# A change to a kernel

A Trainium2 kernel in raw Bass. Each change is traced through the code before it is run; then its result is given, and at the end why.

## The inputs

From the reference program:

~~~python
D_MODEL = 1024
BATCH = 1
SEQ = 256
DEPTH = 2
CTX_LEN = 256
GRID_W = 64
HEAD_DIM = 64
AXIS_DIM = HEAD_DIM // 2
ATTN_WIDTH = D_MODEL // 2
N_Q_HEADS = ATTN_WIDTH // HEAD_DIM
N_KV_HEADS = N_Q_HEADS // 4
KV_WIDTH = N_KV_HEADS * HEAD_DIM
FOURIER_WIDTH = D_MODEL // 4
FOURIER_GROUP = 64
N_FOURIER_GROUPS = FOURIER_WIDTH // FOURIER_GROUP
GMLP_WIDTH = D_MODEL // 4
GMLP_HEAD = 64
N_GMLP_HEADS = GMLP_WIDTH // GMLP_HEAD
CHUNK = 128
Q_BLOCK = 128
MIX_WIDTH = ATTN_WIDTH + FOURIER_WIDTH + GMLP_WIDTH
IN_WIDTH = ATTN_WIDTH + 2 * KV_WIDTH + FOURIER_WIDTH + 2 * GMLP_WIDTH
SPLITS = [ATTN_WIDTH, ATTN_WIDTH + KV_WIDTH, ATTN_WIDTH + 2 * KV_WIDTH,
          ATTN_WIDTH + 2 * KV_WIDTH + FOURIER_WIDTH,
          ATTN_WIDTH + 2 * KV_WIDTH + FOURIER_WIDTH + GMLP_WIDTH]
D_FF = 4 * D_MODEL
ROPE_THETA = 10000.0
EPS = 1e-6
MOBA_HEADS = 4
DIFF_HEADS = 4
DSA_HEADS = 4
DIFF_V_DIM = 2 * HEAD_DIM
IDX_HEADS = 8
IDX_DIM = 64
MOBA_BLOCK = 256
MOBA_TOPK = 3
def setup_inputs(seed=0):
    out = dict(first_inputs(seed))
    for name, value in second_inputs(seed + 1).items():
        if name != "x":
            out[name + "_2"] = value
    return out
def setup_inputs(seed=0):
    import zlib
    import numpy as np
    out = dict(_drawn_inputs(seed))
    spreads = {}
    factors = {'norm1_g': 5.821,
     'norm2_g': 3.144,
     'q_norm_g': 8.0,
     'k_norm_g': 8.0,
     'gmlp_v_g': 8.0,
     'b_spatial': 8.0,
     'q_norm_g_2': 11.096,
     'k_norm_g_2': 10.555,
     'diff_lambda_2': 3.998,
     'diff_subln_g_2': 8.0,
     'ffn_norm_g_2': 7.93}
    for name, (base, spread) in spreads.items():
        noise = np.random.default_rng([zlib.crc32(name.encode()), seed]).standard_normal(out[name].shape)
        drawn = base * np.exp(spread * noise) if base else spread * noise
        out[name] = __import__('jax').numpy.asarray(drawn.astype(out[name].dtype))
    for name, factor in factors.items():
        out[name] = (out[name] * factor).astype(out[name].dtype)
    return out
~~~

## The kernel

This version passes the check below. Parts that the changes do not touch are left out, as marked.

~~~python
from contextlib import ExitStack
import numpy as np
import concourse.bass as bass
from concourse import mybir
F32 = mybir.dt.float32
F32R = mybir.dt.float32r
BF16 = mybir.dt.bfloat16
ALU = mybir.AluOpType
ACT = mybir.ActivationFunctionType
AX = mybir.AxisListType
P = 128
D = 1024
KT = D // P
NT = 256
TT = NT // P
DH = 64
# ... lines 17 to 20 left out
RAW, SPLIT, LEAD = 8, 5, 4
SPLIT2, MIXES = 6, 6
W = 512
# ... lines 24 to 26 left out
MQ, MK, MV, DQ, DK, DV, SQ, SK, SV, IQ, IK, IW, IN2 = (
# ... lines 28 to 35 left out
def constant_table():
# ... lines 37 to 44 left out
    norm = 1.0 / np.sqrt(NT * DH)
# ... lines 46 to 63 left out
        self.now, self.value, self.slots, self.final, self.first2 = {}, {}, [], False, 10 ** 6
    def again(self):
        self.now, self.slots, self.final = {}, [], True
    def put(self, name, key):
        self.now[name] = self.now.get(name, 0) + 1
        self.value[name, key] = self.now[name]
    def at(self, name, key):
        return self.value[name, key] if self.final else self.value.get((name, key), 1)
def tiles(ap, k):
    return ap.rearrange("p (k n) -> p k n", k=k)
def heads_of(ap):
    return ap.rearrange("p t (h d) -> p t h d", d=DH)
def build(nc, A, consts, out, n):
    top = ExitStack()
    with top:
        def sb(name, shape, dt=F32, stack=top):
# ... lines 80 to 88 left out
        w_hi = sb("w_hi", [P, SPLIT, 1024], F32R)
        const = sb("const", [P, sum(CONSTS.values())])
        cols, at = {}, 0
# ... lines 92 to 151 left out
        with ExitStack() as s:
            gains2 = sb("gains2", [P, DEPTH, 3, 2, DH], F32, s)
            w_hi2 = sb("w_hi2", [P, SPLIT2 - SPLIT, 1024], F32R, s)
            sub_g = sb("sub_g", [P, DEPTH], F32, s)
            with ExitStack() as s2:
                proj2 = sb("proj2", [P, TT, IN2], F32, s2)
# ... lines 158 to 161 left out
                score = sb("score", [P, TT, NT], F32, s2)
# ... lines 163 to 178 left out
        bank = [pair_bank[:, i, :] for i in range(2)]
# ... lines 180 to 183 left out
        multiplied = sem("multiplied")
        tile_full = sem("tile_full")
        drained = sem("drained")
# ... lines 187 to 201 left out
        ada_turned = sem("ada_turned")
# ... lines 203 to 222 left out
        mix_full = sem("mix_full")
        mix_hi = sem("mix_hi")
# ... lines 225 to 250 left out
        stored = sem("stored")
        act_order = sem("act_order")
# ... lines 253 to 264 stand in the diff
                1: [("dft", 0, CTX, 1), ("unit", 0, 4), ("gate", 0, 4, 6, CTX), ("ada", 0, 5, 7)],
                2: [("fmix", 0, CTX), ("head_sq", 0, 5), ("gate", 0, 4, 6, X), ("gate", 0, 5, 7, CTX)],
                3: [("qturn", 0, 4, 5), ("unit", 0, 5), ("gate", 0, 5, 7, X), ("ada", 0, 8, 6)],
                4: [("dft", 0, X, 0), ("gelu_in", 0, CTX), ("turn", 0, 8, 6), ("ada", 0, 9, 7)],
                5: [("dft", 0, X, 1), ("gelu_tanh", 0, CTX), ("turn", 0, 9, 7), ("ada", 0, 6, 6)],
                6: [("qturn", 0, 5, 5), ("gelu_out", 0, CTX), ("turn", 0, 6, 6), ("ada", 0, 7, 7)],
                7: [("fmix", 0, X), ("gelu_norm", 0, CTX), ("turn", 0, 7, 7), ("ada", 1, 2, 6)],
# ... lines 272 to 280 left out
            ("attend", 1): {
# ... lines 282 to 284 left out
                3: [("wsp", 1), ("gelu_norm", 1, X), ("turn", 1, 8, 6), ("ada", 1, 9, 7)],
                4: [("spat", 1, X), ("turn", 1, 9, 7), ("ada", 1, 6, 6)],
                5: [("gmix", 1, X), ("turn", 1, 6, 6), ("ada", 1, 7, 7)],
                6: [("turn", 1, 7, 7)]},
            ("mlp1", 1): {2: [("ada", 1, 10, 7)], 5: [("gate", 1, 10, 7, X)], 8: [("ada", 1, 11, 7)], 11: [("gate", 1, 11, 7, X)]},
        }
# ... lines 291 to 328 stand in the diff
        HALVES = {0: 2, 1: 1}
        def streams_of(l):
# ... lines 331 to 363 left out
        def steps1(l):
            out_ = []
            for s in streams_of(l):
                keys = 2 if s == CTX else 4
                for i in range(NQ1 // 2):
                    for qt in range(TT):
                        c = (2 * s + qt) * P
                        kv = i // 2
                        out_.append(dict(
# ... lines 373 to 377 left out
                            group=2 * streams_of(l).index(s) + i // 2, last=i % 2 == 1 and qt == 1, out=(4, 2 * (i // 2), s * NT)))
# ... lines 379 to 391 left out
        def steps2(l):
            def plain(q, k, v, group, masks, mix):
                made = []
                for qt in range(TT):
                    for i in range(2):
                        e = (qt + 1) * P
                        made.append(dict(
# ... lines 399 to 403 left out
                            group=group, last=i == 1 and qt == 1, out=(7, mix, 0)))
                return made
            diff = []
            for qt in range(TT):
                for h in range(4):
                    e = (qt + 1) * P
                    diff.append(dict(
# ... lines 411 to 415 left out
                        group=qt, last=h == 3, out=(7, None, qt)))
# ... lines 417 to 419 left out
        def units1(l):
# ... lines 421 to 435 left out
                         [proj1[:, 2 * s + t, c + j * P:c + (j + 1) * P] for j in range(2) for t in range(TT)],
                         q_t[:, 2 * i:2 * i + 2, s * NT:(s + 1) * NT], DH ** -0.5, Q1)
# ... lines 438 to 445 stand in the diff
                x = heads_of(proj2[:, :, c:c + nh * DH])
                block = dict(BLOCKS2)[name]
                out_.append(dict(
                    key=("two", l, len(out_)), s=X, n=nh, x=x, c=c - block, block=name,
                    cos=rope[2][0] if g is None else cos_g2[:, g], sin=rope[2][1] if g is None else sin_g2[:, g],
                    dst=[ikdup[:, :, i:i + 1, :] for i in range(2)] if one else [x],
                    turn=[ikdup[:, t].rearrange("p h d -> p (h d)") for t in range(TT)] if one else
                         [proj2[:, t, c + j * P:c + (j + 1) * P] for j in range(2) for t in range(TT)],
                    out=pairs_t[:, p0:p0 + (1 if one else 2), :], scale=DH ** -0.5 if q else None,
                    axes=1, normed=g is not None, sq=head_sq2, a=rope_a2, b=head_sq2, r=len(out_)))
            return out_
        def rows2_bank(j, t):
            return bank[3 + (2 * j + t) % 3]
        def down_bank(key, gs, ch, g):
            if key == "out2":
                return bank[(4, 2, 5, 3)[2 * ch + g - 2]]
            if key == "out1":
                return bank[g if len(gs) == 4 else 2 * ch + g - 2]
            return bank[3 + g if len(gs) == 4 else 1 + 2 * ch + g]
        def norm_bank(m, i):
            return bank[3 + i % 4] if m % 2 else bank[i % 3]
        def scratch_of(u, name):
            return heads_of(tiles(u[name][:, u["r"] % 2, 0:TT * u["n"] * DH], TT))
        LOGITS = ((0, 0, 4), (0, 4, 4), (1, 0, 2), (1, 2, 2), (1, 4, 2), (1, 6, 2))
        BLOCK2 = {name: j for j, (name, _) in enumerate(BLOCKS2)}
        diff_sq = const[:, sum(CONSTS[k] for k in ("ident", "sel_c", "dft_n")):][:, 0:4 * P]
        mix_more = cols["dft_n"].rearrange("p (i t c) -> p i t c", i=2, c=P)
# ... lines 473 to 492 stand in the diff
            def extras(self, stage, l, step):
                for what, *args in FILL.get((stage, l), {}).get(step, ()):
                    if what == "ada":
                        self.ada(*args)
                    elif what == "turn":
# ... lines 498 to 540 left out
            def norm_half(self, l, half): pass
            def split(self, i): pass
# ... lines 543 to 564 left out
            def extras2(self, table, l, step):
                for what, *args in table.get(step, ()):
# ... lines 567 to 576 left out
                    elif what == "drain":
# ... lines 578 to 596 left out
            def first(self, l, r): pass
            def second(self, l, r): pass
            def turn2(self, l, r): pass
            def logits(self, l, g): pass
            def search(self, l, t, rounds): pass
# ... lines 602 to 605 left out
            def score(self, st, j): pass
            def weigh(self, st, j): pass
            def mix(self, st, j): pass
            def tables2(self, l): pass
            def lambdas(self, l): pass
            def index_scale(self, l): pass
# ... lines 612 to 615 left out
        class Sync(Phases):
            def put(self, kind, used, src_of):
                e, r = self.e, self.i % RAW
                if self.i >= RAW:
                    e.wait_ge(multiplied, n.at("multiplied", self.i - RAW))
                for dst, src in src_of(raw[:, r, :]):
                    e.dma_start(dst, src).then_inc(raw_loaded[r], 16)
                    n.put(f"raw_loaded{r}", self.i)
                n.slots.append((kind, used))
                self.i += 1
# ... lines 626 to 632 left out
            def ada(self, l, b, bk):
                src = A["w_ada"][l].rearrange("(k p) n -> p k n", p=P)
                for q in range(4):
                    self.put("ada", 1024, lambda r: [(tiles(r, 2), src[:, 2 * q:2 * q + 2, b * W:(b + 1) * W])])
            def rows1(self, l):
                src = A["w_in"][l].rearrange("(k p) n -> p k n", p=P)
# ... lines 639 to 644 left out
            def down(self, key, l, h, nk, gs, m):
                w = {"out1": "w_out", "mlp1": "w_mlp2", "out2": "w_out_2", "mlp2": "w_down_2"}[key]
                src = A[w][l].rearrange("(k p) n -> p k n", p=P)
                k0 = h * nk if key == "mlp1" else 0
# ... lines 649 to 652 left out
            def up1(self, l, h):
                src = A["w_mlp1"][l].rearrange("(k p) n -> p k n", p=P)
                npair = FF1 // 256 // HALVES[l]
                for j in range(npair):
                    for q in range(2):
                        c = (h * npair + j) * 256
                        self.put("w", 1024, lambda r: [(tiles(r, 4), src[:, 4 * q:4 * q + 4, c:c + 256])])
                        self.extras("mlp1", l, 32 * h + 2 * j + q)
            def rows2(self, l):
# ... lines 662 to 673 stand in the diff
                for j in range(FF2 // 256):
                    for w in ("w_gate_2", "w_up_2"):
                        src = A[w][l].rearrange("(k p) n -> p k n", p=P)
                        for q in range(2):
                            self.put("w", 1024, lambda r: [(tiles(r, 4), src[:, 4 * q:4 * q + 4, j * 256:(j + 1) * 256])])
            def finish(self):
                for ch in range(2):
                    for t in range(TT):
                        self.e.wait_ge(residual_new, n.at("residual_new", ("mlp2", DEPTH - 1, 0, ch, 2 + t)))
                        self.e.dma_start(out[0][t * P:(t + 1) * P, ch * W:(ch + 1) * W],
                                         residual[:, 2 + t, ch * W:(ch + 1) * W]).then_inc(stored, 16)
                self.e.wait_ge(stored, 4 * 16)
        class Pool(Phases):
# ... lines 687 to 692 left out
            def first_xnorm(self, l):
                for s in (CTX, X):
                    self.e.wait_ge(xvar_ready, n.at("xvar_ready", (0, 2 * s + 1)))
                    nc.gpsimd.tensor_tensor(xrstd[:, 0, 2 * s:2 * s + 2], xvar[:, 0, 2 * s:2 * s + 2], neg_half[:, 0:2], ALU.pow).then_inc(xrstd_ready, 1)
                    for t in range(TT):
                        n.value["xrstd_ready", (0, 2 * s + t)] = n.now.get("xrstd_ready", 0) + 1
# ... lines 699 to 704 stand in the diff
                        e.dma_start(gains1[:, l, at_:at_ + w], A[k][l:l + 1, :].broadcast_to([P, w])).then_inc(late_params_in, 16)
                        at_ += w
                    e.dma_start(b_sp[:, l], A["b_spatial"][l].rearrange("h p -> p h"), allow_slow_non_contiguous=True).then_inc(late_params_in, 16)
                self.load_spatial(0)
            def second_params(self):
                e = self.e
                e.wait_ge(residual_new, n.at("residual_new", ("mlp1", 1, 0, 1, 3)))
                for l in range(DEPTH):
                    for i, k in enumerate(("q_norm_g_2", "k_norm_g_2")):
                        e.dma_start(gains2[:, l, :, i, :], A[k][l:l + 1].broadcast_to([P, 3, DH])).then_inc(params2_in, 16)
                    e.dma_start(tiles(lam_in[:, l], 4), A["diff_lambda_2"][l:l + 1].broadcast_to([P, 4, DH])).then_inc(params2_in, 16)
# ... lines 716 to 724 left out
            def ada(self, l, b, bk):
                if b in GATES:
# ... lines 727 to 729 left out
                    self.e.dma_start(gate_bias[:, bk % 2, :], A["b_ada"][l:l + 1, b * W:(b + 1) * W].broadcast_to([P, W])).then_inc(gate_bias_in[bk % 2], 16)
# ... lines 731 to 780 left out
            def rows2(self, l):
# ... lines 782 to 784 left out
            def first(self, l, r):
# ... lines 786 to 790 left out
            def out2(self, l):
# ... lines 792 to 818 left out
        class Scalar(Splitting):
# ... lines 820 to 824 left out
            def split(self, i):
# ... lines 826 to 831 left out
                nc.scalar.copy(hi_of(i)[:, 0:w], raw[:, i % RAW, 0:w]).then_inc(hi_ready, 1)
                n.put("hi_ready", i)
            def start(self):
                e = self.e
                for i, src in enumerate((A["c_ctx"], A["c"][0])):
                    e.dma_start(cond_rows[KT * i:KT * (i + 1), :], src.rearrange("(k p) -> k p", p=P)).then_inc(cond_in, 16)
                for l in range(DEPTH):
                    e.dma_start(param_rows[6 * KT * l:6 * KT * (l + 1), :], A["b_ada"][l].rearrange("(j p) -> j p", p=P)).then_inc(params_in, 16)
                for i, k in enumerate(("norm1_g", "norm2_g")):
                    r0 = 6 * KT * DEPTH + i * DEPTH * KT
                    e.dma_start(param_rows[r0:r0 + DEPTH * KT, :], A[k].rearrange("l (k p) -> (l k) p", p=P)).then_inc(params_in, 16)
                e.wait_ge(turned, n.at("turned", "cond"))
                nc.scalar.activation(cond_raw[:], bank[1][:, 0:2 * KT].rearrange("p (s k) -> p k s", s=2), ACT.Exp, scale=-1.0).then_inc(cond_exp, 1)
# ... lines 845 to 850 left out
            def ada(self, l, b, bk):
                super().ada(l, b, bk)
                self.e.wait_ge(multiplied, n.at("ada_full", (l, b)))
                nc.scalar.copy(mod_rows[:, bk % 2, :], bank[bk][:]).then_inc(ada_rows, 1)
                n.put("ada_rows", (l, b))
            def square(self, m, g, ch, key):
# ... lines 857 to 860 left out
                nc.scalar.activation(junk[:], residual[:, g, ch * W:(ch + 1) * W], ACT.Square,
                                     accum_out=stat[:, m, g, ch:ch + 1]).then_inc(x_squares, 1)
# ... lines 863 to 865 left out
            def norm_half(self, l, half):
# ... lines 867 to 878 left out
            def turn_out(self, u, b):
                self.e.wait_ge(turned, n.at("turned", u["key"]))
                w = u["out"].shape[1]
                src = tiles(bank[b][:, 0:w * NT], w)
                if u["scale"] is None:
                    nc.scalar.copy(u["out"], src).then_inc(turned_out, 1)
                else:
                    nc.scalar.mul(u["out"], src, u["scale"]).then_inc(turned_out, 1)
# ... lines 887 to 892 left out
            def rows1(self, l):
                us = units1(l)
                gs = tiles_of(l)
                for j, (name, c) in enumerate(BLOCKS1):
# ... lines 897 to 902 left out
                    for g in (0, 1, 2, 3) if name == "kvf" else gs:
# ... lines 904 to 907 left out
                        wd = 256 if g not in gs else W
                        nc.scalar.copy(proj1[:, g, c:c + wd], bank[3 + g][:, 0:wd]).then_inc(drained, 1)
                        n.put("drained", ("rows1", l, j, g))
# ... lines 911 to 920 left out
            def dft(self, l, s, i):
                self.e.wait_ge(dft_full, n.at("dft_full", (l, s, i)))
                nc.scalar.copy(four[:, i, :], bank[5][:]).then_inc(dft_out, 1)
# ... lines 924 to 926 left out
            def mix_out(self, key, b, k, c):
                self.e.wait_ge(mix_full, n.at("mix_full", key))
                nc.scalar.copy(act_hi[:, k:k + 2, c:c + NT], tiles(b, 2)).then_inc(mix_hi, 1)
                n.put("mix_hi", key)
            def spatial_turn(self, l):
                self.e.wait_ge(turned, n.at("turned", ("w_sp", l)))
                nc.scalar.copy(w_sp_t[:], tiles(bank[5][:], 4)).then_inc(turned_out, 1)
# ... lines 934 to 952 left out
            def out_(self, st, j):
# ... lines 954 to 957 left out
                nc.scalar.copy(act_hi[:, k:k + 2, c:c + NT], tiles(bank[b][:], 2)).then_inc(mix_hi, 1)
# ... lines 959 to 961 left out
            def body(self, st, j):
                e, key, w = self.e, st["key"], st["keys"]
                for a in range(2):
# ... lines 965 to 967 left out
                    nc.scalar.copy(probs_t1[:, j % 2, a, 0:w, :], tiles(bank[2 + a][:, 0:w * P], w)).then_inc(prob_t, 1)
# ... lines 969 to 975 left out
            def score(self, st, j):
                self.exps(st, j, probs2)
            def weigh(self, st, j):
# ... lines 979 to 982 left out
                nc.scalar.copy(mix_of(j)[:, 0:w, :], tiles(bank[6][:, 0:w * P], w)).then_inc(prob_t, 1)
                n.put("prob_t", (key, j))
            def mix(self, st, j):
# ... lines 986 to 994 left out
            def diff_turn(self, l, t):
                self.e.wait_ge(mix_full, n.at("mix_full", ("diff", l, t)))
                nc.scalar.mul(act_hi[:, 2 + 2 * t:4 + 2 * t, 0:NT], tiles(bank[2][:], 2), sub_g[:, l:l + 1]).then_inc(mix_hi, 1)
                n.put("mix_hi", ("diff", l, t))
            def down(self, key, l, h, nk, gs, m):
                slots = kslots(key, l, nk)
# ... lines 1001 to 1009 left out
            def up1(self, l, h):
                e = self.e
                count = FF1 // 128 // HALVES[l] if l == 0 else FF1 // 256
                def drain(f):
# ... lines 1014 to 1022 left out
                for j in range(FF1 // 256 // HALVES[l]):
# ... lines 1024 to 1026 left out
                    for f in (2 * j, 2 * j + 1) if l == 0 else (j,):
                        drain(f)
            def rows2(self, l):
                self.steps = steps2(l)
                if l == 0:
                    self.further()
                for step in range(29):
                    self.step()
# ... lines 1035 to 1054 stand in the diff
                else:
                    nc.scalar.copy(proj2[:, t, c:c + wd], b[:, 0:wd]).then_inc(drained, 1)
                n.put("drained", ("rows2", l, j, t))
            def turn2(self, l, r):
                self.turn_out(units2(l)[r], 2)
# ... lines 1060 to 1064 left out
            def logits(self, l, g):
                t, _, count = LOGITS[g]
                wd = (t + 1) * P * count
# ... lines 1068 to 1070 left out
                nc.scalar.activation(relu_t[:, g % 2, 0:wd], bank[2][:, 0:wd], ACT.Relu).then_inc(logit_relu, 1)
                n.put("logit_relu", (l, g))
            def up2(self, l):
                e = self.e
                for j in range(FF2 // 256):
# ... lines 1076 to 1086 left out
                    nc.scalar.copy(hid2_hi[:, 2 * j:2 * j + 2, :], tiles(fb2[:, j % 2, :], 2)).then_inc(gate_hi, 1)
                    n.put("gate_hi", (l, j))
        class Vector(Splitting):
# ... lines 1090 to 1093 left out
            def split(self, i):
# ... lines 1095 to 1119 left out
            def norm_half(self, l, half):
                self.norm_part(0, 0, 0, (CTX, X), half * KT // 2, (half + 1) * KT // 2)
            def turn_mod(self, l, b, bk):
                self.e.wait_ge(ada_turned, n.at("ada_turned", (l, b)))
# ... lines 1124 to 1126 left out
            def gate_rows(self, l, b, bk, s):
                self.e.wait_ge(gate_bias_in[bk % 2], 16 * n.at(f"gate_bias_in{bk % 2}", (l, b)))
                self.e.wait_ge(ada_turned, n.at("ada_turned", ("gate", l, b, s)))
                c = (b % 2) * W
                nc.vector.tensor_tensor(gate_b[:, s, c:c + W], bank[bk][:], gate_bias[:, bk % 2, :], ALU.add).then_inc(mod_ready, 1)
# ... lines 1132 to 1149 left out
            def norm_part(self, m, l, which, streams, k0, k1):
                e = self.e
                for b in (24 * which + k0) // 4, (24 * which + 8 + k0) // 4, (24 * which + k1 - 1) // 4, (24 * which + 8 + k1 - 1) // 4:
                    e.wait_ge(mod_ready, n.at("mod_ready", ("turn", l, b)))
# ... lines 1154 to 1217 left out
            def first_half(self, u, drained_keys):
# ... lines 1219 to 1229 left out
                x, t1, t2, sin, wd = u["x"], scratch_of(u, "a"), scratch_of(u, "b"), u["sin"], DH // u["axes"] // 2
# ... lines 1231 to 1240 left out
                else:
                    for t in range(TT):
                        xv, tv = (v[:, t].rearrange("p h (a b w) -> p h a b w", b=2, w=wd) for v in (x, t2))
                        sv = sin[:, t].rearrange("p (a b w) -> p a b w", b=2, w=wd)
# ... lines 1245 to 1354 left out
            def score(self, st, j):
# ... lines 1356 to 1360 left out
            def weigh(self, st, j):
# ... lines 1362 to 1378 left out
            def mix(self, st, j):
                if not st["diff"]:
                    self.out_(st, j)
                elif st["last"]:
                    b, _, t = st["out"]
# ... lines 1384 to 1391 left out
            def diff_norm(self, l, t):
                x = tiles(diff_rows[:, t, :], 4)
                self.e.wait_ge(rstd_ready, n.at("rstd_ready", ("diff", l, t)))
# ... lines 1395 to 1397 left out
            def diff_turn(self, l, t):
                self.e.wait_ge(mix_hi, n.at("mix_hi", ("diff", l, t)))
# ... lines 1400 to 1408 left out
            def down(self, key, l, h, nk, gs, m):
                slots = kslots(key, l, nk)
# ... lines 1411 to 1444 left out
            def rows2(self, l):
# ... lines 1446 to 1457 left out
            def first(self, l, r):
                u = units2(l)[r]
                self.first_half(u, [("rows2", l, BLOCK2[u["block"]], t) for t in range(TT)])
            def second(self, l, r):
# ... lines 1462 to 1468 stand in the diff
                t, h0, count = LOGITS[g]
                wd = (t + 1) * P
                sc = score[:, t, 0:wd]
                self.e.wait_ge(logit_relu, n.at("logit_relu", (l, g)))
                for h in range(h0, h0 + count):
                    x = relu_t[:, g % 2, (h - h0) * wd:(h - h0 + 1) * wd]
                    nc.vector.scalar_tensor_tensor(sc, x, proj2[:, t, IW + h:IW + h + 1], sc if h else causal(t), ALU.mult, ALU.add).then_inc(logit_used, 1)
                    n.put("logit_used", (l, g))
                    self.e.wait_ge(logit_used, n.now["logit_used"])
            def search(self, l, t, rounds):
# ... lines 1479 to 1508 left out
        class Tensor(Phases):
# ... lines 1510 to 1517 left out
            def took(self, ins, key=None):
                ins.then_inc(multiplied, 1)
                n.put("multiplied", self.i)
                if key is not None:
                    n.value["multiplied", key] = n.now["multiplied"]
                self.i += 1
# ... lines 1524 to 1526 left out
            def start(self):
# ... lines 1528 to 1530 left out
                nc.tensor.transpose(bank[1][:, 0:2 * KT], cond_rows[:], ident[0:2 * KT, 0:2 * KT]).then_inc(turned, 1)
# ... lines 1532 to 1538 left out
            def norm_half(self, l, half):
# ... lines 1540 to 1560 left out
            def turn_mod(self, l, b, bk):
# ... lines 1562 to 1565 left out
                ins.then_inc(ada_turned, 1)
                n.put("ada_turned", (l, b))
                self.ada_before = {**self.ada_before, bk: ("turn", l, b)}
            def gate_rows(self, l, b, bk, s):
# ... lines 1570 to 1572 left out
                nc.tensor.matmul(bank[bk][:], sel_b[:, s, :], mod_rows[:, bk % 2, :], start=True, stop=True,
                                 skip_group_check=True).then_inc(ada_turned, 1)
# ... lines 1575 to 1606 left out
            def rows1(self, l):
# ... lines 1608 to 1612 left out
                for j, (name, c) in enumerate(BLOCKS1):
                    gs = (0, 1, 2, 3) if name == "kvf" else tiles_of(l)
                    for q in range(4):
# ... lines 1616 to 1619 left out
                        for g in gs:
                            wd = 256 if g not in tiles_of(l) else W
                            if q == 0 and j:
                                e.wait_ge(drained, n.at("drained", ("rows1", l, j - 1, g)))
# ... lines 1624 to 1635 left out
            def turn(self, u, b):
# ... lines 1637 to 1708 left out
            def values(self, st, j):
# ... lines 1710 to 1712 left out
                if j and st["group"] != self.steps[j - 1]["group"]:
                    e.wait_ge(mix_lo, n.at("mix_lo", (key, st["group"] - 1)))
# ... lines 1715 to 1719 left out
            def pre(self, st, j):
                self.scores(st, j)
                self.e.wait_ge(drained, n.at("drained", ("rows1", st["key"][1], 2, tiles_of(st["key"][1])[-1])))
# ... lines 1723 to 1735 left out
                    self.values(self.steps[j - 1], j - 1)
            def post(self, st, j):
# ... lines 1738 to 1744 stand in the diff
                if j:
                    e.wait_ge(exped, n.at("exped", (key, j - 1, 1)))
# ... lines 1747 to 1753 left out
            def weigh(self, st, j):
# ... lines 1755 to 1764 left out
            def mix(self, st, j):
                e, key, keys = self.e, st["key"], st["keys"]
                l = key[1]
# ... lines 1768 to 1774 stand in the diff
                        e.wait_ge(mix_lo, n.at("mix_lo", (key, 2)))
                for kt in range(keys):
                    if st["diff"]:
# ... lines 1778 to 1783 left out
            def diff_turn(self, l, t):
                e = self.e
                e.wait_ge(rows_ready, n.at("rows_ready", ("diff", l, 0)))
                e.wait_ge(rows_ready, n.at("rows_ready", ("diff", l, 1)))
# ... lines 1788 to 1795 left out
            def down(self, key, l, h, nk, gs, m):
                e = self.e
                def src(k, g):
# ... lines 1799 to 1807 left out
                def wait_for(k):
# ... lines 1809 to 1815 left out
                    elif key == "mlp2":
                        e.wait_ge(hidden, n.at("hidden", ("two", l, k // 2)))
                    else:
                        for kk in (k, k + 1):
                            e.wait_ge(hidden, n.at("hidden", (l, h, kk if l == 0 else k // 2)))
                slots = kslots(key, l, nk)
                if key == "out2":
                    e.wait_ge(drained, n.at("drained", ("rows2", l, 6, 1)))
                    self.turn_bank()
                for j, (ch, k) in enumerate(slots):
                    if key == "out2":
                        self.extras2(OUT2, l, j)
                    start, end = ends(slots, ch)
                    if ch == 0 or key == "out2":
                        wait_for(k)
                    w = self.take(2)
                    for g in gs:
                        b = down_bank(key, gs, ch, g)
                        if key == "out2" and ch and j == start:
                            e.wait_ge(drained, n.at("drained", ("rows2", l, 7, g - 2)))
                        if len(gs) == 4 and ch and j == start:
                            e.wait_ge(residual_new, n.at("residual_new", (key, l, h, 0, g)))
                        for kk in range(2):
                            ins = self.three(b[:], src(k + kk, g), [v[:, kk, :] for v in w], j == start and kk == 0)
                        if j == end and g != gs[-1]:
                            self.filled(ins, (key, l, h, ch, g))
                    self.took(ins, (key, l, h, ch, gs[-1]) if j == end else None)
                    if key == "mlp1":
                        self.extras("mlp1", l, 32 * h + 16 + j if l == 0 else 32 + j)
            def up1(self, l, h):
# ... lines 1846 to 1848 left out
                for j in range(FF1 // 256 // HALVES[l]):
                    for q in range(2):
# ... lines 1851 to 1871 left out
                        self.took(ins, ("up1", l, h, idx) if q == 1 else None)
                        self.extras("mlp1", l, 32 * h + 2 * j + q)
            def rows2(self, l):
# ... lines 1875 to 1882 stand in the diff
                            if q == 0 and 2 * j + t >= 3:
# ... lines 1884 to 1898 stand in the diff
                    signal, name, key = self.turn_before
                    self.e.wait_ge(signal, n.at(name, key))
            def turn2(self, l, r):
                u = units2(l)[r]
                self.turn_bank()
                self.turn(u, 2)
                self.turn_before = (turned_out, "turned_out", u["key"])
            def logits(self, l, g):
                t, h0, count = LOGITS[g]
# ... lines 1908 to 1914 stand in the diff
                    ins = nc.tensor.matmul(bank[2][:, (h - h0) * wd:(h - h0 + 1) * wd], pair("iq", h, t * P, t * P + P),
                                           pairs_t[half:half + DH, PAIR["ik"], 0:wd], start=True, stop=True)
# ... lines 1917 to 1940 left out
        def _(eng):
            program(Sync(eng))
        @block.tensor
        def _(eng):
            program(Tensor(eng))
        @block.scalar
        def _(eng):
            program(Scalar(eng))
        @block.vector
        def _(eng):
            program(Vector(eng))
        @block.gpsimd
        def _(eng):
# ... lines 1954 to 1962 left out
    for _ in range(2):
# ... lines 1964 to 1971 left out
~~~

## The check

Each version is built for the chip and then run in the instruction-level simulator with its race detector on. The run must end, and the outputs must be finite and agree with the reference within bounds. A version can fail by a data race, a semaphore race, a deadlock, NaN or inf, wrong values, a read of memory that it has not written, or a refusal by the build. The simulator fills memory that was never written with NaN and refuses most reads of bytes that still belong to an earlier tile.

## Change 1, to the kernel above

~~~diff
--- before.py
+++ after.py
@@ -253,12 +253,12 @@
         dve_order = sem("dve_order")
         block = top.enter_context(nc.Block())
         BLOCKS1 = (("kvf", K1), ("q", Q1), ("ug", U1))
-        BLOCKS2 = (("dq", DQ), ("dk", DK), ("iq", IQ), ("dv", DV), ("ik", IK), ("mqk", MQ), ("sqk", SQ), ("mv_sv", MV))
+        BLOCKS2 = (("iq", IQ), ("mv_ik", IK), ("dq", DQ), ("dk", DK), ("dv", DV), ("mqk", MQ), ("sqk", SQ), ("sv", SV))
         FILL = {
             ("start", 0): {0: [("ada", 0, 2, 6), ("params", 0)],
                            1: [("ada", 0, 0, 7), ("xnorm", 0), ("turn", 0, 2, 6), ("turn", 0, 0, 7), ("norm_half", 0, 0),
                                ("ada", 0, 3, 6), ("ada", 0, 1, 7), ("turn", 0, 3, 6), ("turn", 0, 1, 7), ("split", 16), ("split", 17),
-                               ("norm_half", 0, 1), ("split", 18), ("split", 19)]},
+                               ("split", 18), ("split", 19), ("norm_half", 0, 1)]},
             ("rows1", 0): {9: [("unit", 0, 2)], 10: [("unit", 0, 3), ("qturn", 0, 2, 0)], 11: [("qturn", 0, 3, 1)]},
             ("attend", 0): {
                 0: [("dft", 0, CTX, 0), ("head_sq", 0, 4), ("ada", 0, 4, 6)],
@@ -291,38 +291,38 @@
         FILL2 = {
             1: [("tables",)], 2: [("lam",)],
             3: [("drain", 0, 0), ("drain", 0, 1)],
-            4: [("first", 0)],
-            5: [("second", 0), ("first", 1), ("turn", 0)],
-            6: [("second", 1), ("turn", 1)],
-            7: [("drain", 1, 0), ("drain", 1, 1)],
-            8: [("first", 2)],
-            9: [("second", 2), ("first", 3), ("turn", 2)],
-            10: [("second", 3), ("turn", 3)],
-            11: [("drain", 2, 0), ("drain", 2, 1), ("score", 0)],
-            12: [("weigh", 0), ("first", 4), ("second", 4), ("score", 1)],
-            13: [("weigh", 1), ("first", 5), ("second", 5), ("score", 2)],
-            14: [("weigh", 2), ("turn", 4), ("score", 3)],
-            15: [("drain", 3, 0), ("weigh", 3), ("drain", 3, 1), ("turn", 5), ("score", 4)],
-            16: [("weigh", 4), ("mix", 0), ("mix", 1), ("drain", 4, 0), ("drain", 4, 1), ("score", 5)],
-            17: [("weigh", 5), ("mix", 2), ("mix", 3), ("first", 6), ("second", 6), ("index_scale",), ("turn", 6), ("score", 6)],
-            18: [("weigh", 6), ("mix", 4), ("logits", 0), ("logits", 1), ("score", 7)],
-            19: [("weigh", 7), ("mix", 5), ("mix", 6), ("logits", 2)],
-            20: [("drain", 5, 0), ("drain", 5, 1), ("mix", 7), ("logits", 3)],
-            21: [("logits", 4), ("first", 7), ("square", 0)],
-            22: [("logits", 5), ("second", 7), ("first", 8), ("turn", 7), ("square", 1)],
-            23: [("second", 8), ("turn", 8), ("norm", 0), ("search", 0, 2)],
-            24: [("drain", 6, 0), ("drain", 6, 1), ("search", 0, 3), ("norm", 1), ("turn_rows", 0), ("score", 8)],
-            25: [("weigh", 8), ("search", 0, 3), ("turn_rows", 1), ("first", 9), ("score", 9)],
-            26: [("weigh", 9), ("second", 9), ("first", 10), ("turn", 9), ("score", 10)],
-            27: [("weigh", 10), ("second", 10), ("turn", 10), ("search", 1, 2), ("score", 11)],
-            28: [("drain", 7, 0), ("weigh", 11), ("drain", 7, 1), ("search", 1, 1), ("score", 12)],
+            4: [("first", 0), ("second", 0)],
+            5: [("first", 1), ("second", 1), ("turn", 0)],
+            6: [("drain", 1, 0), ("drain", 1, 1), ("turn", 1)],
+            7: [("first", 2), ("second", 2), ("index_scale",), ("turn", 2), ("logits", 0)],
+            8: [("logits", 1)],
+            9: [("logits", 2)],
+            10: [("drain", 2, 0), ("drain", 2, 1), ("logits", 3)],
+            11: [("first", 3), ("logits", 4)],
+            12: [("second", 3), ("first", 4), ("turn", 3)],
+            13: [("second", 4), ("turn", 4), ("logits", 5)],
+            14: [("drain", 3, 0), ("drain", 3, 1), ("search", 0, 3)],
+            15: [("first", 5), ("search", 0, 1)],
+            16: [("second", 5), ("first", 6), ("turn", 5)],
+            17: [("second", 6), ("turn", 6), ("score", 0)],
+            18: [("drain", 4, 0), ("weigh", 0), ("drain", 4, 1), ("search", 0, 2), ("score", 1)],
+            19: [("weigh", 1), ("mix", 0), ("search", 0, 2), ("score", 2)],
+            20: [("weigh", 2), ("mix", 1), ("search", 1, 1), ("score", 3)],
+            21: [("weigh", 3), ("mix", 2), ("search", 1, 1), ("score", 4)],
+            22: [("drain", 5, 0), ("weigh", 4), ("mix", 3), ("drain", 5, 1), ("score", 5)],
+            23: [("weigh", 5), ("mix", 4), ("first", 7), ("score", 6)],
+            24: [("weigh", 6), ("mix", 5), ("second", 7), ("square", 0), ("first", 8), ("turn", 7), ("score", 7)],
+            25: [("weigh", 7), ("mix", 6), ("second", 8), ("turn", 8), ("norm", 0), ("score", 8)],
+            26: [("drain", 6, 0), ("weigh", 8), ("mix", 7), ("drain", 6, 1), ("search", 1, 1), ("score", 9)],
+            27: [("weigh", 9), ("mix", 8), ("first", 9), ("square", 1), ("score", 10)],
+            28: [("drain", 7, 0), ("weigh", 10), ("mix", 9), ("drain", 7, 1), ("second", 9), ("first", 10), ("norm", 1), ("turn", 9), ("score", 11)],
         }
         OUT2 = {
-            0: [("weigh", 12), ("mix", 8), ("mix", 9), ("search", 1, 2), ("score", 13)],
-            1: [("weigh", 13), ("mix", 10), ("mix", 11), ("search", 1, 3), ("score", 14)],
-            2: [("weigh", 14), ("score", 15)],
-            3: [("weigh", 15), ("mix", 12), ("mix", 13)],
-            4: [("mix", 14)],
+            0: [("weigh", 11), ("mix", 10), ("second", 10), ("turn_rows", 0), ("turn", 10), ("turn_rows", 1), ("score", 12)],
+            1: [("weigh", 12), ("mix", 11), ("search", 1, 2), ("score", 13)],
+            2: [("weigh", 13), ("search", 1, 3), ("mix", 12), ("score", 14)],
+            3: [("weigh", 14), ("mix", 13), ("score", 15)],
+            4: [("weigh", 15), ("mix", 14)],
             5: [("mix", 15)],
         }
         GATES = (4, 5, 10, 11)
@@ -438,8 +438,8 @@
             return out_
         def units2(l):
             out_ = []
-            for name, c, p0, g, q in (("dq", DQ, 4, 2, 1), ("dq", DQ + 256, 6, 2, 1), ("dk", DK, 8, 3, 0), ("dk", DK + 256, 10, 3, 0),
-                                      ("iq", IQ, 16, None, 1), ("iq", IQ + 256, 18, None, 1), ("ik", IK, 20, None, 0),
+            for name, c, p0, g, q in (("iq", IQ, 16, None, 1), ("iq", IQ + 256, 18, None, 1), ("mv_ik", IK, 20, None, 0),
+                                      ("dq", DQ, 4, 2, 1), ("dq", DQ + 256, 6, 2, 1), ("dk", DK, 8, 3, 0), ("dk", DK + 256, 10, 3, 0),
                                       ("mqk", MQ, 0, 0, 1), ("mqk", MK, 2, 1, 0), ("sqk", SQ, 12, 4, 1), ("sqk", SK, 14, 5, 0)):
                 one = c == IK
                 nh = 1 if one else 4
@@ -473,20 +473,16 @@
         def mix_of(j):
             return probs_t2[:, j % MIXES] if j % MIXES < 4 else mix_more[:, j % MIXES - 4]
         def hi_of(i):
-            r = i - n.first2
-            if r < 0:
+            r = (i - n.first2) % SPLIT2
+            if i < n.first2:
                 return w_hi[:, i % SPLIT, :]
-            return w_hi[:, r % SPLIT2, :] if r % SPLIT2 < SPLIT else w_hi2[:, r % SPLIT2 - SPLIT, :]
+            return w_hi[:, (n.first2 + r) % SPLIT, :] if r < SPLIT else w_hi2[:, r - SPLIT, :]
         def hi_before(i):
             r = i - n.first2
-            if r < 0:
-                return i - SPLIT
-            if r >= SPLIT2:
-                return i - SPLIT2
-            return n.first2 - 1 - (n.first2 - 1 - r) % SPLIT if r < SPLIT else n.first2 - 3
+            return i - SPLIT if r < SPLIT else n.first2 - 1 if r < SPLIT2 else i - SPLIT2
         def rows2_blocks():
-            return [(j, name, c, 1 if name == "ik" else 4, KT if name == "ik" else 2, IN2 - IK if name == "ik" else W)
-                    for j, (name, c) in enumerate(BLOCKS2)]
+            shape = dict(mv_ik=(256 + IN2 - IK, (3, 3, 2)), sv=(256, (4, 4)))
+            return [(j, name, c, *shape.get(name, (W, (2, 2, 2, 2)))) for j, (name, c) in enumerate(BLOCKS2)]
         class Phases:
             def __init__(self, eng):
                 self.e, self.i = eng, 0
@@ -662,12 +658,14 @@
                 if l == 0:
                     n.first2 = self.i
                 src = A["w_in_2"][l].rearrange("(k p) n -> p k n", p=P)
-                for j, name, c, ns, nk, wd in rows2_blocks():
-                    for q in range(ns):
-                        ks = slice(nk * q, nk * q + nk)
-                        if name == "mv_sv":
-                            self.put("w", 1024, lambda r: [(tiles(r, 2)[:, :, 0:256], src[:, ks, MV:MV + 256]),
-                                                           (tiles(r, 2)[:, :, 256:512], src[:, ks, SV:SV + 256])])
+                for j, name, c, wd, slots in rows2_blocks():
+                    k = 0
+                    for nk in slots:
+                        ks = slice(k, k + nk)
+                        k += nk
+                        if name == "mv_ik":
+                            self.put("w", nk * wd, lambda r: [(tiles(r[:, 0:nk * wd], nk)[:, :, 0:256], src[:, ks, MV:MV + 256]),
+                                                              (tiles(r[:, 0:nk * wd], nk)[:, :, 256:wd], src[:, ks, IK:IN2])])
                         else:
                             self.put("w", nk * wd, lambda r: [(tiles(r[:, 0:nk * wd], nk), src[:, ks, c:c + wd])])
             def up2(self, l):
@@ -699,6 +697,7 @@
                     n.put("xrstd_ready", (0, s, "both"))
             def late_params(self):
                 e = self.e
+                e.wait_ge(ada_turned, n.at("ada_turned", (0, 1)))
                 for l in range(DEPTH):
                     at_ = 0
                     for k, w in (("q_norm_g", DH), ("k_norm_g", DH), ("gmlp_v_g", 256)):
@@ -1035,20 +1034,20 @@
                     self.extras2(FILL2, l, step)
             def drain2(self, l, j, t):
                 us = units2(l)
-                _, name, c, _, _, wd = rows2_blocks()[j]
+                _, name, c, wd, _ = rows2_blocks()[j]
                 b = rows2_bank(j, t)
                 self.full(("rows2", l, j, t))
                 for u in us:
                     if u["block"] == name and u["normed"]:
-                        if t == 0 and u["r"] >= 2:
+                        if t == 0:
                             self.e.wait_ge(rows_ready, n.at("rows_ready", us[u["r"] - 2]["key"]))
                         w = u["n"] * DH
                         nc.scalar.activation(tiles(u["sq"][:, u["r"] % 2, 0:TT * w], TT)[:, t, :], b[:, u["c"]:u["c"] + w],
                                              ACT.Square).then_inc(head_squares, 1)
                         n.put("head_squares", (u["key"], t))
-                if name == "mv_sv":
-                    nc.scalar.copy(proj2[:, t, MV:MV + 256], b[:, 0:256])
-                    nc.scalar.copy(proj2[:, t, SV:SV + 256], b[:, 256:512]).then_inc(drained, 1)
+                if name == "mv_ik":
+                    nc.scalar.copy(proj2[:, t, IK:IN2], b[:, 256:wd])
+                    nc.scalar.copy(proj2[:, t, MV:MV + 256], b[:, 0:256]).then_inc(drained, 1)
                 elif name == "iq":
                     nc.scalar.copy(proj2[:, t, c:c + wd].rearrange("p (i a d) -> p a i d", a=2, d=DH),
                                    b[:, 0:wd].rearrange("p (a i d) -> p a i d", a=2, d=DH)).then_inc(drained, 1)
@@ -1462,7 +1461,7 @@
                 self.second_half(units2(l)[r])
             def index_scale(self, l):
                 for t in range(TT):
-                    self.e.wait_ge(drained, n.at("drained", ("rows2", l, BLOCK2["ik"], t)))
+                    self.e.wait_ge(drained, n.at("drained", ("rows2", l, BLOCK2["mv_ik"], t)))
                 self.order(nc.vector.tensor_scalar(proj2[:, :, IW:IW + IH], proj2[:, :, IW:IW + IH],
                                                    float(np.float32(IH ** -0.5)), None, ALU.mult))
             def logits(self, l, g):
@@ -1738,7 +1737,7 @@
                 self.values(st, j)
             def score(self, st, j):
                 e, key, w = self.e, st["key"], st["keys"] * P
-                u = units2(key[1])[(3, 3, 8, 10)[st["group"]]]
+                u = units2(key[1])[(6, 6, 8, 10)[st["group"]]]
                 e.wait_ge(turned_out, n.at("turned_out", u["key"]))
                 if st["group"] == 3:
                     e.wait_ge(seen_ready, n.at("seen_ready", (key[1], st["keys"] - 1)))
@@ -1768,7 +1767,7 @@
                 e.wait_ge(prob_t, n.at("prob_t", (key, j)))
                 if j == 0 or st["group"] != self.steps[j - 1]["group"]:
                     for t in range(TT):
-                        e.wait_ge(drained, n.at("drained", ("rows2", l, BLOCK2["dv" if st["diff"] else "mv_sv"], t)))
+                        e.wait_ge(drained, n.at("drained", ("rows2", l, BLOCK2["dv" if st["diff"] else "mv_ik" if st["group"] == 2 else "sv"], t)))
                     if st["group"] in (1, 2):
                         e.wait_ge(diff_drained, n.at("diff_drained", (l, st["group"] - 1)))
                     elif st["group"] == 3:
@@ -1875,8 +1874,9 @@
                 e, m = self.e, 4 + 2 * l
                 self.steps = steps2(l)
                 step = 0
-                for j, name, c, ns, nk, wd in rows2_blocks():
-                    for q in range(ns):
+                for j, name, c, wd, slots in rows2_blocks():
+                    k0 = 0
+                    for q, nk in enumerate(slots):
                         w = self.take(nk)
                         for t in range(TT):
                             b = rows2_bank(j, t)
@@ -1884,15 +1884,16 @@
                                 pj, pt = divmod(2 * j + t - 3, 2)
                                 e.wait_ge(drained, n.at("drained", ("rows2", l, pj, pt)))
                             for kk in range(nk):
-                                k = nk * q + kk
+                                k = k0 + kk
                                 if j == 0 and t == 0 and kk == 0:
                                     e.wait_ge(norm_lo, n.at("norm_lo", (m, q)))
                                 ins = self.three(b[:, 0:wd], self.act_of(k, 2 + t), [v[:, kk, :] for v in w], k == 0)
-                            if q == ns - 1 and t == 0:
+                            if q == len(slots) - 1 and t == 0:
                                 self.filled(ins, ("rows2", l, j, t))
-                        self.took(ins, ("rows2", l, j, 1) if q == ns - 1 else None)
+                        self.took(ins, ("rows2", l, j, 1) if q == len(slots) - 1 else None)
                         self.extras2(FILL2, l, step)
                         step += 1
+                        k0 += nk
             turn_before = None
             def turn_bank(self):
                 if self.turn_before is not None:
@@ -1908,7 +1909,7 @@
                 wd = (t + 1) * P
                 self.turn_bank()
                 if g == 0:
-                    for u in units2(l)[4:7]:
+                    for u in units2(l)[0:3]:
                         self.e.wait_ge(turned_out, n.at("turned_out", u["key"]))
                 half = DH * (h0 // 4)
                 for h in range(h0, h0 + count):
~~~

### Trace

1. Hunks in order.
- BLOCKS2 is reordered: `iq`, `mv_ik`, `dq`, `dk`, `dv`, `mqk`, `sqk`, `sv`.
- In the start FILL, `("norm_half", 0, 1)` moves after `("split", 19)`.
- FILL2 and OUT2 are rescheduled. `("turn", 10)` and both `turn_rows` move into OUT2[0]; all three use bank 2.
- `units2` is reordered, so `r`, its parity and its scratch slots change.
- `hi_of` and `hi_before` get a new slot rotation over `w_hi` and `w_hi2`.
- `rows2_blocks` has new slot shapes, and Sync has new DMAs into `raw`.
- `late_params` waits on `ada_turned` (0, 1).
- `drain2` changes its `rows_ready` guard and its `mv_ik` copies.
- `index_scale`, the unit index in `score`, the block name in `mix`, Tensor `rows2` and the `logits` slice follow the reorder.

2. Do the slots still count 29? `iq` has 4 (steps 0-3), `mv_ik` 3 (4-6), `dq` 4 (7-10), `dk` 4 (11-14), `dv` 4 (15-18), `mqk` 4 (19-22), `sqk` 4 (23-26) and `sv` 2 (27-28). The total is 29, equal to Scalar's `range(29)`. The drains stand at 3, 6, 10, 14, 18, 22, 26 and 28, each on the last step of its block.

3. Widths. `IN2 - IK` is 64 + 8 = 72, so `mv_ik` is 328 wide. Slots (3,3,2) use 984, 984 and 656 elements of 1024. `sv` uses 4 × 256 = 1024. In PSUM 328 fp32 is 1312 bytes, below one 2 KiB bank. Tensor's `k0` goes 0, 3, 6 and then covers k = 7; `start` is `k == 0`. The DMA puts MV in columns 0:256 and IK in 256:328, and the drain copies 256:wd to `IK:IN2` and 0:256 to MV. The second copy carries `drained`. The Trainium skill's PSUM page calls the ScalarE queue strict FIFO, so the second copy follows the first.

4. Bank rotation in rows2. Block 1, t=1 waits on drained (0, 0), which ScalarE issues at step 3. Block 7 uses 3+14%3 = 5 and 3+15%3 = 3. Block 6 uses banks 3 and 4. Out2 uses banks 4 and 2 for ch 0 and banks 5 and 3 for ch 1. Its wait on drained (rows2, 6, 1) frees bank 4, and the ch 1 wait on block 7 frees 5 and 3. Bank 2 is kept for step 9.

5. Weight slots. For i = first2 + r with r = 0..4, the slot is `w_hi[(first2+r) % 5]`; its last user is i-5, which `hi_before` returns. At r = 5 the slot is `w_hi2[0]`, gated by first2-1. At r = 6 the slot returns to r = 0's, and `hi_before` gives i-6. Both functions agree.

6. Scratch `head_sq2[r % 2]`. Drain of `dq` (r = 3, 4) at step 10 waits on rows_ready of units 1 and 2, issued at steps 5 and 7. `dk` (5, 6) at 14 waits on units 3 and 4, from steps 12 and 13. `mqk` (7, 8) at 22 waits on 5 and 6, from 16 and 17. `sqk` (9, 10) at 26 waits on 7 and 8, from 24 and 25. The smallest normed r is 3, so dropping `u["r"] >= 2` never indexes below zero.

7. Attention order. The list gives dk's second unit r = 6, MK 8 and SK 10, matching `(6, 6, 8, 10)`. Score 0 follows turn 6 at step 17; score 8 follows turn 8 at 25; score 12 follows turn 10 in OUT2[0]. Logits wait on units 0:3, all turned by step 7, and `index_scale` precedes logits 0 on VectorE. Search 0 totals 3+1+2+2 = 8 rounds; search 1 totals 1+1+1+2+3 = 8, ending before score 14. The old totals were 2+3+3 and 2+1+2+3, also 8. `mix_of` has six slots and mix trails weigh by about one step. Mix 4 comes after mix 3's drain, mix 8 after mix 7's, and mix 12 after mix 11. Values: `dv` drains at 18 before mix 0 at 19, and `sv` at 28 before mix 12.

8. Start and late params. Splits 18 and 19 need multiplied 13 and 14, which belong to `("ada", 0, 1, 7)`, slots 12-15, issued earlier. The later `norm_half` blocks nothing there. `("turn", 0, 1, 7)` creates `ada_turned` (0, 1). Where Pool calls `late_params` is left out. A call before `first_xnorm` would make a cycle; the printed lines do not show one.

9. Bank 2 at the start of out2. Tensor's `down` runs `self.turn_bank()` once before the slot loop, then `self.extras2(OUT2, l, j)` at slot 0. Formerly OUT2 held no user of bank 2. Now OUT2[0] issues, in order, turn_rows 0, turn 10, turn_rows 1 and score 12. The first out2 slot then writes `down_bank` for ch 0, g 3, which is `bank[2]`. Is turn 10 protected? Score 12 is group 3 and waits on `turned_out` of unit 10, so ScalarE has read that result.

10. Is turn_rows 1 protected? ScalarE's `diff_turn` reads `tiles(bank[2][:], 2)` for t = 1 and then raises `mix_hi`. This comes after the turn 10 copy, so score 12's `turned_out` wait does not cover it. Score 12's other printed waits are `seen_ready` for key block 0 and `exped` of step 11, both produced by work queued before. `turn_bank()` is not called again between turn_rows 1 and `self.three(b[:], ...)`.

11. Only `wait_for(k)` at slot 0 could close it. The `kslots` order and the out2 branch are left out. Slot 0 cannot be k = 0 or k = 6, because mix 11 and mix 15 are issued at slots 1 and 5 and Tensor would block on itself. It is thus a diff part, k = 2 or 4. A wait for k = 2 covers ("diff", l, 0) only, leaving the t = 1 read open; a wait for k = 4 would cover it. No printed line shows the latter. The matmul with start on bank 2 would then be unordered with ScalarE's read of the same bank and quadrants, which the PSUM page names as a collision.

12. Weighing. The shapes, slot rotation, unit parity and score guards all close. The open place is bank 2 after turn_rows 1, whose protecting `turn_bank()` call stands ahead of the moved work. The Pool wait is a smaller doubt, because its call site is hidden. The forecast is a race on bank 2 between out2's first matmul for g 3 and the evacuation of the second diff transpose; a first slot that waits on the second diff part would avert it.

Verdict before the run: it fails with a data race (chance of passing: 40 in 100).

### Result

The version failed with a data race.

~~~text
PsumBankConflict: PSUM bank conflict (core 0): Activation READ(bank2) and the earlier PE WRITE(bank2) both use PSUM bank 2, partitions 0-31, and nothing orders them: the earlier instruction is PE instruction #4876 and engine Activation is only synchronized with PE instructions through #4860.
Prior Instruction I-6891 :  PE Matmult out=[dt.float32@bank2_set:[[512, 128], [1, 512]]] in=[dt.float32r@w_hi2_set+512:[[1024, 128], [1, 512]], dt.float32r@act_lo_set+1664:[[4096, 128], [1, 128]]] start_tensor_calc=False stop_tensor_calc=True tile_size=(128, 128) tile_position=(0, 0)  update:S[multiplied]++1
Current Instruction I-12554 : ACT Activation wait:S[mix_full]>=8 out=[dt.float32r@act_hi_set+2048:[[4096, 128], [512, 2], [1, 256]]] in=[dt.float32@bank2_set:[[512, 128], [1, 512]], 0, dt.float32@sub_g_set:[[2, 128], [1, 1]], 0] func=ActivationFunctionType.Identity  update:S[mix_hi]++1
~~~

## Trying a fix

Steps 9 to 11 found it. PE #4876 is out2's slot 0: `act_lo_set+1664` is 3 × 512 + 128, so k = 2 and 3, g = 3. Activation, synchronized only through #4860, still reads bank2 into `act_hi_set+2048`, k = 4: `("diff", l, 1)`. Slot 0 needs that part's `mix_hi` after OUT2[0].

~~~diff
--- before.py
+++ after.py
@@ -1825,4 +1825,6 @@
                     if key == "out2":
                         self.extras2(OUT2, l, j)
+                        if j == 0:
+                            e.wait_ge(mix_hi, n.at("mix_hi", ("diff", l, 1)))
                     start, end = ends(slots, ch)
                     if ch == 0 or key == "out2":
~~~

ScalarE raises `mix_hi` for `("diff", l, 1)` on the instruction that reads bank 2, so the wait puts out2's first write after that read, and ScalarE's queue order covers turn 10 as well. TensorE has already issued turn_rows 1 and score 12 by then, so no cycle shows. Banks 4, 5 and 3 keep their `drained` waits. The risk is a second fault in the rescheduled scratch or bank use behind left-out lines. Chance of passing: 77 in 100.

The patched version failed with a data race.

~~~text
PsumBankConflict: PSUM bank conflict (core 0): PE WRITE(bank2) and the earlier DVE READ(bank2) both use PSUM bank 2, partitions 0-31, and nothing orders them: the earlier instruction is DVE instruction #1029 and engine PE is only synchronized with DVE instructions through #1028. Two engines may not access one 2048-byte PSUM bank within the same 32-partition quadrant at the same time, reads included and whether or not their bytes overlap (here partitions 0-127 on DVE and 0-127 on PE): the bank is one single-ported RAM per partition and the hardware does not arbitrate. On trn2 the NEFF runs to completion and NRT reports TRAINIUM_NC_ERROR_TYPE_PSUM_COLLISION (NRT_EXEC_COMPLETED_WITH_ERR, code 1004), a colliding read can return corrupted data and a colliding Activation or DVE write is mostly dropped; measured for every pairing of a PE write, an Activation read or write and a DVE read or write in one block, clean across quadrants and across banks. Order the two with a semaphore wait, or put them on different banks. (neuron-cc's scheduler fences such pairs, in a pass concourse does not run
~~~

### A second try, on top of the first

The first patch put the Activation read first but fell short: the second diff part has another reader of bank 2. Vector's `diff_turn` waits on that part's `mix_hi`, so it runs after the signal the patch waits for; likely it takes bank 2 again to form the low part in `act_lo`. OUT2[0] queues turn_rows 0 and 1 with no Vector work named between them, so DVE #1028 and #1029 are likely their ends. Slot 0, k = 2, likely waits through `wait_for(2)` for #1028 alone, then writes `bank[2]` for g = 3 against #1029. Still at fault is turn_rows 1 moved behind `self.turn_bank()`. TensorE needs the end of Vector's work on k = 4; `wait_for(4)`, which the later slot needs for `act_lo`, supplies it.

~~~diff
--- before.py
+++ after.py
@@ -1826,5 +1826,5 @@
                         self.extras2(OUT2, l, j)
                         if j == 0:
-                            e.wait_ge(mix_hi, n.at("mix_hi", ("diff", l, 1)))
+                            wait_for(4)
                     start, end = ends(slots, ch)
                     if ch == 0 or key == "out2":
~~~

The slot for k = 4 multiplies `act_lo` that Vector's `diff_turn` writes for t = 1, so `wait_for(4)` should order slot 0 after #1029, and, as Vector waits on `mix_hi`, after ScalarE's read too. Both transposes are already issued, so no cycle shows. ch 1 keeps banks 5 and 3. The body of `wait_for` is left out, and later uses of the moved units or layer 1 may hide another fault. Chance of passing: 77 in 100.

The patched version passed the check.

The pass fits the reading that slot 0 needed Vector's end on k = 4. That Vector's `diff_turn` reads bank 2 there, and what `wait_for(4)` waits for, are inferred: the lines are left out, and the second message names only DVE #1029. The patch cures the fault and keeps change 1's schedule. It gives up an overlap: g = 2 on bank 4 is held too, though bank 2 is written for g = 3. The patched version was not run on a chip.

## Why change 1 failed

The rule is in the message and the PSUM page: two engines must not use one bank and quadrant at once. Every reader of what a bank holds therefore has to end before another engine writes that bank in the same quadrants, and a signal from the first reader does not speak for one that starts on that signal.

Before the change, both diff transposes and turn 10 stood in FILL2, ahead of the `turn_bank()` call in `down`, and OUT2 held none of them. A chip could go wrong here too: the matmul could overwrite the transpose before it is read, or collide with the read and raise PSUM_COLLISION.

The trace in hindsight. The forecast was right, for the real cause. Steps 9 to 11 decided it: the `turn_bank()` call stands before the moved `turn_rows`, and score 12's wait stops at unit 10. The trace named ScalarE as the reader at risk; the second run showed a VectorE read that it had not listed.

Step 11 rested on the left-out `kslots` and out2 branch of `wait_for`, and left k = 2 or 4 open; the first message's operand offset settles k = 2. Its remark that a wait for k = 4 would cover the read is borne out by the last run. Step 8's doubt about where Pool calls `late_params` rested on left-out lines; the patched version keeps that wait and ran to its end, so it makes no deadlock in the simulator.

To carry over. When users of a shared PSUM bank are moved past a one-time wait that guarded its next writer, list every reader after the move, on each engine, and find waits before the writer that together cover all of them. A wait on an earlier reader, of the same queue or of another engine, does not by itself cover a later one.
